# A change to a kernel

A Trainium2 kernel in raw Bass. Each change is traced through the code before it is run; then its result is given, and at the end why.

## The inputs

From the reference program:

~~~python
D_MODEL = 1024
BATCH = 1
SEQ = 256
DEPTH = 1
N_META = 16
BLOCK_Q = 128
EPS = 1e-6
MLA_HEADS = 8
MLA_Q_RANK = 256
MLA_KV_RANK = 256
MLA_NOPE_DIM = 64
MLA_ROPE_DIM = 32
MLA_V_DIM = 64
MLA_QK_DIM = MLA_NOPE_DIM + MLA_ROPE_DIM
ROPE_THETA = 10000.0
DIFF_HEADS = 4
DIFF_HEAD_DIM = 64
DIFF_V_DIM = 2 * DIFF_HEAD_DIM
DIFF_QK_WIDTH = DIFF_HEADS * 2 * DIFF_HEAD_DIM
DIFF_V_WIDTH = DIFF_HEADS * DIFF_V_DIM
NUM_BUCKETS = 32
MAX_DISTANCE = 128
_S1 = MLA_Q_RANK
_S2 = _S1 + MLA_KV_RANK
_S3 = _S2 + MLA_ROPE_DIM
_S4 = _S3 + DIFF_QK_WIDTH
_S5 = _S4 + DIFF_QK_WIDTH
IN_WIDTH = _S5 + DIFF_V_WIDTH
IN_SPLITS = (_S1, _S2, _S3, _S4, _S5)
MIX_WIDTH = MLA_HEADS * MLA_V_DIM + DIFF_V_WIDTH
PEER_HEADS = 8
PEER_N_KEYS = 128
PEER_N_EXPERTS = PEER_N_KEYS * PEER_N_KEYS
PEER_TOPK = 16
PEER_QUERY_DIM = 256
PEER_SUBKEY_DIM = PEER_QUERY_DIM // 2
PEER_CHUNK = 128
MEM_LEN = 256
HEAD_DIM = 64
CONV_CH = D_MODEL // 4
MOBA_WIDTH = D_MODEL // 2
GLA_WIDTH = D_MODEL // 4
def setup_inputs(seed=0):
    out = dict(first_inputs(seed))
    for name, value in second_inputs(seed + 1).items():
        if name != "x":
            out[name + "_2"] = value
    return out
def setup_inputs(seed=0):
    import zlib
    import numpy as np
    out = dict(_drawn_inputs(seed))
    spreads = {}
    factors = {'mla_q_norm': 5.27,
     'mla_kv_norm': 4.521,
     'mla_qk_norm_q': 5.222,
     'mla_qk_norm_k': 5.171,
     'sc_conv_b_2': 6.914,
     'gla_b_gate_2': 8.0,
     'gla_norm_g_2': 4.787,
     'norm_xattn_g_2': 8.0,
     'norm_mem_g_2': 8.0,
     'ffn_conv_b_2': 27.752,
     'norm_ffn_g_2': 8.0}
    for name, (base, spread) in spreads.items():
        noise = np.random.default_rng([zlib.crc32(name.encode()), seed]).standard_normal(out[name].shape)
        drawn = base * np.exp(spread * noise) if base else spread * noise
        out[name] = __import__('jax').numpy.asarray(drawn.astype(out[name].dtype))
    for name, factor in factors.items():
        out[name] = (out[name] * factor).astype(out[name].dtype)
    return out
~~~

## The kernel

This version passes the check below. Parts that the changes do not touch are left out, as marked.

~~~python
from contextlib import ExitStack
import math
import numpy as np
import concourse.bass as bass
from concourse import mybir
F32 = mybir.dt.float32
F32R = mybir.dt.float32r
BF16 = mybir.dt.bfloat16
U32 = mybir.dt.uint32
ALU = mybir.AluOpType
ACT = mybir.ActivationFunctionType
AX = mybir.AxisListType
P = 128
D = 1024
KT = D // P
NQ = 256
N_META = 16
NK = NQ + N_META
EPS = 1e-6
NEG = -1e30
RING = 4
LOADS_AHEAD = RING + 2
QK, NOPE, ROPE, HEADS = 96, 64, 32, 8
DH = 4
LAMBDA_INIT = 0.8 - 0.6 * math.exp(0.0)
BUCKETS, MAX_DIST = 32, 128
# ... lines 27 to 37 left out
B_IN = 0
# ... lines 39 to 60 left out
for _name, _n in (("ident", 128), ("iota", 128), ("blk64", 128), ("rot", QK), ("cos", NK), ("sin", NK),
                  ("mask", 2 * NK), ("bucket", LINE), ("rel", 2 * NQ), ("gmask", CHUNK), ("gblk", 256)):
# ... lines 63 to 73 stand in the diff
class At:
    def __init__(self, first, i=0, stride=0):
        self.first, self.i, self.stride = first, i, stride
    def plus(self, k):
        return At(self.first + k, self.i, self.stride)
    def mod(self, m):
        assert self.stride % m == 0
        return self.first % m
    def div(self, m):
        assert self.stride % m == 0
        return self.value(self.first // m, self.stride // m)
    def value(self, first=None, stride=None):
        first = self.first if first is None else first
        stride = self.stride if stride is None else stride
        return first + self.i * stride if stride else first
def build(nc, dram):
    ctx = ExitStack()
    with ctx:
# ... lines 92 to 94 left out
        def sem(name):
            if name not in sems:
                sems[name] = ctx.enter_context(nc.semaphore(name))
            return sems[name]
        raw = sb("raw", [P, RING, D])
        w_hi = sb("w_hi", [P, RING, D], F32R)
        w_lo = sb("w_lo", [P, RING, D], F32R)
# ... lines 102 to 104 left out
        kept = sb("kept", [P, N_CONSTS_KEPT])
        ones = sb("ones", [P, P])
        eps = sb("eps", [P, 8])
        kv_mem = sb("kv_mem", [P, RING, NQ])
        a_out = kv_mem
        route_t = sb("route_t", [P, 3, NQ])
# ... lines 111 to 116 stand in the diff
        def area(*shape, rows=P):
            size = int(np.prod(shape))
            a = big[0:rows, cursor[0]:cursor[0] + size]
            cursor[0] += size
            assert cursor[0] <= NKEYS * NQ, cursor[0]
# ... lines 122 to 125 left out
        sq = area(KT * NK)
        xf = area(KT * NK)
        rt = area(NK)
        rb = area(NK)
# ... lines 130 to 137 left out
        cst = area(N_CONSTS - N_CONSTS_KEPT)
        mem_t = res
        h_t = area(KT, NK)
        k_mem = kv_mem[:, 0:2, :]
        v_mem = kv_mem[:, 2:4, :]
        proj = area(9, NK)
        w_uq = area(2, HEADS * QK)
        w_ukv = area(2, HEADS * 128)
# ... lines 146 to 151 stand in the diff
        rope_a = acc_sb[0:QK, :].rearrange("p (h n) -> p h n", h=HEADS)
        scaled = work[:, :, :, :, :].rearrange("p a b c d -> p (a b c d)").bitcast(BF16)[:, 0:3072].rearrange(
            "p (g r a b) -> p g r a b", g=2, r=3, a=4)
        spare = work[:, :, :, :, :].rearrange("p a b c d -> p (a b c d)")
        v_mla = spare[:, 0:3 * 512].rearrange("p (t n) -> p t n", t=3)
# ... lines 157 to 163 left out
        head_of = area(HEADS * QK)
        map_of = area(2 * DH * 64)
        one_in = area(15)
        two_in = area(14)
        pair_in = area(14)
# ... lines 169 to 175 stand in the diff
        rope_sq = d_sq[NOPE:QK, DH * (NQ + NK):]
        bias = area(DH, 2, NK)
        rel_in = area(DH, rows=BUCKETS)
# ... lines 179 to 181 left out
        cursor[0] = common
# ... lines 183 to 199 left out
        cursor[0] = common
# ... lines 201 to 243 left out
        def pcol(name, k=0, rows=P):
            return par[0:rows, PARAMS[name][0] + k:PARAMS[name][0] + k + 1]
# ... lines 246 to 251 left out
        E_MODEL, E_QK, E_64, E_SUB, E_ONE = (eps[:, i:i + 1] for i in range(5))
# ... lines 253 to 256 left out
        def flat2(a):
            return a.rearrange("p a b -> p (a b)")
# ... lines 259 to 265 left out
        M_IN = 0
# ... lines 267 to 274 left out
        R_ATTN, R_MEM, R_PEER, R_MIX, R_XATTN, R_FFN, R_FINAL = range(7)
# ... lines 276 to 305 left out
        def key_tiles(u):
            at = 0
# ... lines 308 to 329 left out
            return sem(f"lo_{owner}"), n.value(before + 1, per)
        block = ctx.enter_context(nc.Block())
# ... lines 332 to 338 stand in the diff
            def next_load(n):
                if B_MEM <= n.first - RING < B_OUT:
                    sp.wait_ge(sem("block_used"), n.first - RING + 1)
                else:
                    sp.wait_ge(*rest_taken(n.plus(-RING)))
                load(n)
            def early(w):
                return (w // 2 if w % 2 else None) if w < 4 * PH else w - 2 * PH
            def store(c, m):
# ... lines 348 to 358 stand in the diff
            for k in range(B_BESIDE - B_EARLY):
                next_load(At(B_EARLY + LOADS_AHEAD + k))
                store(At(2 * PH + k), At(M_QUERY + 4 * PH + k + 1))
            with sp.Fori(0, EARLY_G // RING - 2) as i:
# ... lines 363 to 398 left out
        def _(pool):
            def lo(n):
                pool.wait_ge(sem("hi_done"), n.value(taken(n.first)))
# ... lines 402 to 404 left out
            def los(a, b):
                for n in range(a, b):
                    if lo_owner(n) == "pool":
                        lo(At(n))
            def norm_lo(r, T):
                for k in range(1, KT, 2):
                    pool.wait_ge(sem("rms_hi"), KT * (operands(r) - 1) + k + 1)
                    pool.tensor_tensor(x_k(1, k, T), xf[:, k * T:(k + 1) * T], x_k(0, k, T).bitcast(F32), ALU.subtract
                                       ).then_inc(sem("x_odd"), 1)
# ... lines 414 to 417 left out
                    pool.wait_ge(sem("rms_squares"), KT * r + k + 1)
# ... lines 419 to 424 left out
            def normalise(a, b):
                for u in range(a, b):
# ... lines 427 to 430 left out
                    for t in range(2):
                        s = scores_sb[:, u % 3, t, 0:seen(u, t)]
                        ins = pool.tensor_tensor(s, s, row_inv[:, u % 3, t:t + 1].to_broadcast([P, seen(u, t)]), ALU.mult)
                    ins.then_inc(sem("probs_normed"), 1)
            pool.memset(ones[:, :], 1.0).then_inc(sem("ones_set"), 1)
            for i, v in enumerate((EPS, QK * EPS, 64 * EPS, EPS / (1 - LAMBDA_INIT) ** 2, 1.0)):
                ins = pool.memset(eps[:, i:i + 1], v)
            ins.then_inc(sem("eps_set"), 1)
            pool.memset(one_in, 0.0)
            pool.memset(pair_in, 0.0)
# ... lines 441 to 452 stand in the diff
            pool.tensor_tensor(rope_a[:, :, 0:NQ], q_mla,
                               con("cos", QK, cst)[:, N_META:NK].unsqueeze(1).to_broadcast([QK, HEADS, NQ]),
                               ALU.mult).then_inc(sem("rope_cos"), 1)
            los(B_IN + 9, B_MEM)
            pool.wait_ge(sem("bias_loaded"), 16 * 2 * DH)
            pool.tensor_tensor(
                bias, bias, con("mask", at=cst).rearrange("p (t k) -> p t k", t=2).unsqueeze(1).to_broadcast([P, DH, 2, NK]),
                ALU.add).then_inc(sem("bias_ready"), 1)
# ... lines 461 to 486 left out
            pool.wait_ge(sem("x_odd"), KT // 2 * operands(R_XATTN))
# ... lines 488 to 492 left out
        def _(act):
# ... lines 494 to 497 left out
                    act.wait_ge(sem("block_used"), n.plus(1 - RING).value())
                act.activation(w_hi[:, s, :], raw[:, s, :], ACT.Copy).then_inc(sem("hi_done"), 1)
            ahead = [0]
            def his(upto):
                while ahead[0] < min(upto, N_BLOCKS):
                    if lo_owner(ahead[0]):
                        hi(At(ahead[0]))
                    ahead[0] += 1
            def evacuate(n, m, dst, rows=P, T=NQ, scale=1.0):
                act.wait_ge(sem("block_used"), n + 1)
                act.activation(dst, ps[0:rows, m % 2, 0:T], ACT.Copy, scale=scale).then_inc(sem("bank_free"), 1)
            def squares(src, k, T, n=1):
                act.activation(sq[:, k * T:(k + n) * T], src, ACT.Square).then_inc(sem("rms_squares"), n)
            def sqrt_table():
                act.activation(eps[:, 5:6], eps[:, 4:5], ACT.Sqrt)
# ... lines 513 to 544 stand in the diff
                    act.wait_ge(sem("line_stored"), 16 * h)
                act.activation(line[:, 0:LINE // 2], ps[:, 4, 0:LINE // 2], ACT.Copy)
                act.activation(line[:, LINE // 2:LINE], ps[:, 5, 0:LINE - LINE // 2], ACT.Copy).then_inc(sem("line_ready"), 1)
                act.wait_ge(sem("line_ready"), h + 1)
                act.dma_start(scratch[h, 0:P], line).then_inc(sem("line_stored"), 16)
            def evacuate_in(j):
                his(B_IN + j + 3)
                act.wait_ge(sem("block_used"), B_IN + j + 1)
                b = ps[:, (M_IN + j) % 2]
                if j == 4:
                    act.activation(rope_sq, b[NOPE:QK, 0:NK], ACT.Square)
                    ins = act.activation(rope_k, b[NOPE:QK, 0:NK], ACT.Copy, scale=pcol("qkk")[NOPE:QK])
                elif 5 <= j < 9:
                    act.activation(dq_sq[:, j - 5, :], b[:, N_META:NK], ACT.Square)
                    ins = act.activation(dqn[:, j - 5, :], b[:, N_META:NK], ACT.Copy, scale=pcol("dq"))
                elif 9 <= j < 13:
                    act.activation(dk_sq[:, j - 9, :], b[:, 0:NK], ACT.Square)
                    ins = act.activation(dkn[:, j - 9, :], b[:, 0:NK], ACT.Copy, scale=pcol("dk"))
                else:
                    ins = act.activation(proj[:, j if j < 4 else j - 8, :], b[:, 0:NK], ACT.Copy)
                ins.then_inc(sem("bank_free"), 1)
            def lat_squares(w):
                src, n = ((proj[:, 0:2, N_META:NK], NQ), (proj[:, 2:4, :], NK))[w]
                act.wait_ge(sem("bank_free"), M_IN + 2 * w + 2)
                act.activation(lat_sq[:, w * 2 * NQ:w * 2 * NQ + 2 * n].rearrange("p (a b) -> p a b", a=2), src,
                               ACT.Square).then_inc(sem("lat_squares"), 1)
# ... lines 571 to 578 stand in the diff
                act.activation(v_mla[0:rows, t, :], ps[0:rows, 2 + t % 2, :], ACT.Copy).then_inc(sem("v_ready"), 1)
            def k_out(w):
                act.wait_ge(sem("k_product"), w + 1)
                act.activation(sq[0:NOPE, 4 * w * NK:4 * (w + 1) * NK].rearrange("p (h n) -> p h n", h=4),
# ... lines 583 to 608 stand in the diff
            evacuate_in(6)
            act.wait_ge(sem("line_stored"), 16 * DH)
            for h in range(DH):
                for t in range(2):
# ... lines 613 to 618 stand in the diff
            evacuate_in(8)
            v_out(2)
            evacuate_in(9)
            k_out(0)
            evacuate_in(10)
# ... lines 624 to 626 left out
            act.activation(rk[0:8, 0, :], ps[0:8, 3, 0:NK], ACT.Sqrt, scale=1.0 / QK, bias=E_MODEL[0:8]).then_inc(sem("k_root"), 1)
            evacuate_in(12)
            act.wait_ge(sem("q_sum"), 1)
            for w, e in enumerate((E_QK, E_64)):
                at = q_sums + 16 * w
# ... lines 632 to 643 left out
                    act.wait_ge(sem("block_used"), B_MEM + j + 1)
# ... lines 645 to 652 left out
            def soft(u):
                act.wait_ge(sem("max_ready"), u + 1)
                kind, h = units[u]["kind"], units[u]["head"]
                for t in range(2):
# ... lines 657 to 659 left out
                    ins = act.activation(s, src, ACT.Exp, scale=rq[:, 0, t, h:h + 1] if kind == "mla" else 1.0,
                                         bias=row_max[:, u % 3, t:t + 1], accum_out=row_sum[:, u % 3, t:t + 1])
# ... lines 662 to 678 left out
                act.wait_ge(sem("block_used"), B_OUT2)
# ... lines 680 to 702 left out
            act.activation(sub_r, ps[0:8, 0, 0:NQ], ACT.Sqrt, scale=1.0 / (P * (1 - LAMBDA_INIT) ** 2),
                           bias=E_SUB[0:8]).then_inc(sem("sub_root"), 1)
# ... lines 705 to 711 left out
                act.wait_ge(sem("bank_free"), M_OUT + j + 1)
# ... lines 713 to 719 left out
                act.wait_ge(sem("block_used"), m.plus(B_QUERY - M_QUERY + 1).value())
                if c.first >= RING:
                    act.wait_ge(sem(f"early_stored{c.mod(RING)}"), c.div(RING) * 16)
                act.activation(a_out[:, c.mod(RING), :], ps[:, m.mod(2), 0:NQ], ACT.Gelu).then_inc(sem("bank_free"), 1)
# ... lines 724 to 752 left out
                act.wait_ge(sem("block_used"), d.value(B_PEER + max(2 * d.first, 1), 2 * d.stride))
# ... lines 754 to 768 left out
            act.wait_ge(sem("block_used"), B_IN2 - 3)
# ... lines 770 to 774 left out
            act.dma_start(cst2, dram["consts"][:, N_CONSTS_KEPT:]).then_inc(sem("cst2_loaded"), 16)
# ... lines 776 to 782 left out
            act.wait_ge(sem("block_used"), B_IN2 - 2)
# ... lines 784 to 802 left out
            for n in range(NCH):
                last = csum[:, CHUNK * n + CHUNK - 1:CHUNK * n + CHUNK]
                act.activation(e_end[:, CHUNK * n:CHUNK * n + CHUNK], csum[:, CHUNK * n:CHUNK * n + CHUNK], ACT.Exp,
                               scale=-1.0, bias=last)
# ... lines 807 to 809 left out
            act.wait_ge(sem("bank_free"), M_IN2 + 7)
# ... lines 811 to 832 left out
                act.wait_ge(sem("bank_free"), M_OUT2 + j + 1)
                squares(res[:, j, :], j, NQ)
            act.wait_ge(sem("block_used"), B_XQ)
# ... lines 836 to 843 left out
                act.wait_ge(sem("bank_free"), M_XO + b + 1)
# ... lines 845 to 850 left out
            def taps(p):
                for half, buf in enumerate((conv_a, conv_g)):
                    act.wait_ge(sem("bank_free"), p.value(M_FFN + 2 * p.first + half + 1, 2 * p.stride))
                    if half == 0 and p.first >= 2:
                        act.wait_ge(sem("act_used"), p.value(NKEYS + p.first - 1))
                    act.activation(buf[:, p.mod(2), :], up_out[:, half, p.mod(2), :], ACT.Identity, scale=pvar("cw", 6, 3 * half + 2, p),
                                   bias=pvar("cb", 2, half, p)).then_inc(sem("tap_done"), 1)
# ... lines 858 to 877 left out
            for f in range(2):
                at = slice(4 * f * NQ, 4 * (f + 1) * NQ)
                act.wait_ge(sem("rms_xf"), normed(R_FINAL) + 4 * f + 4)
# ... lines 881 to 883 left out
        def _(dve):
            steps = [0]
            def step(ins):
                steps[0] += 1
                ins.then_inc(sem("dve_step"), 1)
                dve.wait_ge(sem("dve_step"), steps[0])
            def lo(n):
                dve.wait_ge(sem("hi_done"), n.value(taken(n.first)))
# ... lines 892 to 895 left out
            def los(upto):
                while ahead[0] < min(upto, N_BLOCKS):
                    if lo_owner(ahead[0]) == "dve":
                        lo(At(ahead[0]))
                    ahead[0] += 1
            def norm(r, src, gain, T, operand=True):
                dve.wait_ge(sem("rms_root"), r + 1)
                step(dve.reciprocal(rb[:, 0:T], rt[:, 0:T]))
                def lower(k):
                    dve.wait_ge(sem("rms_hi"), KT * (operands(r) - 1) + k + 1)
                    dve.tensor_tensor(x_k(1, k, T), xf[:, k * T:(k + 1) * T], x_k(0, k, T).bitcast(F32), ALU.subtract
                                      ).then_inc(sem("x_even"), 1)
                for k in range(KT):
                    dve.scalar_tensor_tensor(out=xf[:, k * T:(k + 1) * T], in0=src[:, k, :], scalar=pcol(gain, k),
                                             in1=rb[:, 0:T], op0=ALU.mult, op1=ALU.mult).then_inc(sem("rms_xf"), 1)
                    if operand and k % 2:
                        lower(k - 1)
            def gained_lo(r, gain, tiles=range(KT)):
                for k in tiles:
                    dve.wait_ge(sem("rms_hi"), KT * (operands(r) - 1) + k + 1)
                    dve.scalar_tensor_tensor(out=x_k(1, k, NQ), in0=res[:, k, :], scalar=pcol(gain, k), in1=x_k(0, k, NQ).bitcast(F32),
                                             op0=ALU.mult, op1=ALU.subtract).then_inc(sem("x_odd" if k % 2 else "x_even"), 1)
            def inverse_root(r):
                dve.wait_ge(sem("rms_root"), r + 1)
                step(dve.reciprocal(rb[:, 0:NQ], rt[:, 0:NQ]))
# ... lines 921 to 926 stand in the diff
            l0 = PARAMS["lam"][0]
            dve.tensor_tensor(lam[0:64, 0:2], par[0:64, l0:l0 + 4:2], par[0:64, l0 + 1:l0 + 4:2], ALU.mult
                              ).then_inc(sem("lam_ready"), 1)
            dve.wait_ge(sem("windows_zero"), 1)
            dve.memset(one_in[:, 7:8], 1.0)
            dve.memset(pair_in[:, 6:8], 1.0)
            for a in range(2):
                ins = dve.memset(two_in[64 * a:64 * a + 64, 6 + a:7 + a], 1.0)
            ins.then_inc(sem("windows_set"), 1)
            dve.wait_ge(sem("kept_loaded"), 16)
# ... lines 937 to 952 stand in the diff
                    ins = dve.scalar_tensor_tensor(out=dst[:, k, :], in0=src[:, k, :], scalar=pcol(gain, k), in1=r,
                                                   op0=ALU.mult, op1=ALU.mult)
                ins.then_inc(sem("lat_ready"), 1)
            latent_norm(0)
# ... lines 957 to 962 stand in the diff
            dve.tensor_tensor(rope_kc, rope_k, con("cos", QK, cst)[NOPE:QK, :], ALU.mult).then_inc(sem("rope_kc_ready"), 1)
            los(B_IN + 10)
# ... lines 965 to 971 left out
            dve.tensor_tensor(q_mla, q_mla, rope_a[:, :, 0:NQ], ALU.add).then_inc(sem("q_ready"), 1)
# ... lines 973 to 984 left out
            def key_scale(w):
                at = slice(4 * w, 4 * w + 4)
# ... lines 987 to 1004 left out
            def soft_in(u):
# ... lines 1006 to 1024 left out
                if x["kind"] == "diff":
                    if u == U_DIFF:
                        dve.wait_ge(sem("bias_ready"), 1)
                    for t in range(2):
                        ins = dve.scalar_tensor_tensor(out=s[t], in0=src[t], scalar=rq[:, 1, t, 2 * h + x["map"]:2 * h + x["map"] + 1],
                                                       in1=bias[:, h, t, 0:seen(u, t)], op0=ALU.mult, op1=ALU.add)
                elif x["kind"] == "moba":
                    rel = con("rel", at=cst2).rearrange("p (t k) -> p t k", t=2)
                    for t in range(2):
                        ins = dve.scalar_tensor_tensor(out=s[t], in0=rel[:, t, 0:seen(u, t)], scalar=2.0 ** (-8.0 * (h + 1) / MH),
# ... lines 1035 to 1052 left out
            def combine(u):
                dve.wait_ge(sem("row_inverse"), u + 1)
                dve.wait_ge(sem("probs_normed"), u)
                for t in range(2):
                    n = seen(u, t)
                    s = scores_sb[:, u % 3, t, 0:n]
                    ins = dve.scalar_tensor_tensor(out=s, in0=s, scalar=row_inv[:, u % 3, t:t + 1], in1=scores_sb[:, (u - 1) % 3, t, 0:n],
# ... lines 1060 to 1117 left out
                dve.wait_ge(sem("block_used"), n + 1)
                dve.tensor_tensor(dst, ps[:, m % 2, 0:NQ], src, ALU.add).then_inc(sem("bank_free"), 1)
# ... lines 1120 to 1122 left out
            dve.wait_ge(sem("bank_free"), M_QUERY)
            norm(R_PEER, res, "ffn", NQ)
            def top16(src, rest_, vals, idx):
                for half in range(2):
                    at = slice(8 * half, 8 * half + 8)
# ... lines 1128 to 1137 left out
            for j in range(2 * PH):
# ... lines 1139 to 1141 left out
                if j % 2:
                    h = j // 2
                    dve.wait_ge(sem("key_scores_read"), j + 1)
                    for t in range(2):
                        ins = dve.tensor_tensor(cand[:, t, :].rearrange("p (a b) -> p a b", a=TOPK),
# ... lines 1147 to 1211 left out
                    dve.wait_ge(sem("block_used"), c.value(n, c.stride if c.first < EARLY else 2 * c.stride))
# ... lines 1213 to 1230 left out
                dve.wait_ge(sem("bank_free"), M_PEER - RING + 1 + c)
# ... lines 1232 to 1247 left out
            dve.wait_ge(sem("block_used"), B_IN2 - 3)
# ... lines 1249 to 1256 left out
                        dve.wait_ge(sem("block_used"), (B_IN2, N_BLOCKS)[r])
# ... lines 1258 to 1270 left out
                    dve.wait_ge(sem("block_used"), B_IN2 + k + 1)
                    dve.scalar_tensor_tensor(out=proj2[:, tile, :], in0=ps[:, (M_IN2 + k) % 2, 0:NQ],
                                             scalar=0.125 if 6 <= tile < 10 else 1.0, in1=rb[:, 0:NQ], op0=ALU.mult, op1=ALU.mult
                                             ).then_inc(sem("bank_free"), 1)
# ... lines 1275 to 1287 left out
            dve.wait_ge(sem("bank_free"), M_IN2 + 3)
# ... lines 1289 to 1300 left out
            for n in range(NCH - 1):
                dve.wait_ge(sem("gla_update"), n + 1)
                step(dve.tensor_tensor(upd[:, n, :], ps[:, 2 + n % 2, 0:256], con("gblk", at=cst2), ALU.mult))
                ins = dve.scalar_tensor_tensor(out=state[:, n + 1, :], in0=state[:, n, :], scalar=decay[:, n:n + 1],
# ... lines 1305 to 1324 left out
            dve.wait_ge(sem("bank_free"), M_IN2 + 17)
# ... lines 1326 to 1346 left out
            dve.wait_ge(sem("bank_free"), M_XQ)
# ... lines 1348 to 1351 left out
                dve.wait_ge(sem("block_used"), B_XQ + j + 1)
                dve.scalar_tensor_tensor(out=q_x[:, j, :], in0=ps[:, (M_XQ + j) % 2, 0:NQ], scalar=0.125, in1=rb[:, 0:NQ],
                                         op0=ALU.mult, op1=ALU.mult).then_inc(sem("bank_free"), 1)
# ... lines 1355 to 1358 left out
                dve.wait_ge(sem("block_used"), B_XO + b + 1)
                four = flat2(res[:, 4 * b:4 * b + 4, :])
                dve.tensor_tensor(four, banks(2 + 2 * b, 2), four, ALU.add).then_inc(sem("bank_free"), 1)
                los(B_FFN + 1)
                dve.wait_ge(sem("bank_free"), M_XO + b + 1)
# ... lines 1364 to 1366 left out
            def scale(p, half):
                done = B_FFN + 1 + half if p.first == 0 else B_FFN + 3 * p.first + half
                dve.wait_ge(sem("block_used"), p.value(done, 3 * p.stride))
                dve.tensor_tensor(up_out[:, half, p.mod(2), :], ps[:, half, 0:NQ], rb[:, 0:NQ], ALU.mult
                                  ).then_inc(sem("bank_free"), 1)
# ... lines 1372 to 1389 left out
                    dve.wait_ge(sem("block_used"), p.value(B_FFN + 3 * (p.first - 2) + 5, 3 * p.stride))
# ... lines 1391 to 1418 left out
        def _(pe):
            def parts(s, wa, wb, k_hi, k_lo):
                return ((w_hi[:, s, wa:wb], k_hi), (w_hi[:, s, wa:wb], k_lo), (w_lo[:, s, wa:wb], k_hi))
            def arrived(n):
                pe.wait_ge(*rest_taken(n))
            def project(n, m_bank, T=NQ, free=None, ready=None, tiles=range(KT), last=KT - 1):
                if 0 in tiles:
                    arrived(n)
                    if free is not None:
                        pe.wait_ge(*free)
                for k in tiles:
                    if ready is not None and ready(k) is not None:
                        pe.wait_ge(*ready(k))
                    for j, (w, x) in enumerate(parts(n.mod(RING), k * P, k * P + P, x_k(0, k, T), x_k(1, k, T))):
                        mm = pe.matmul(ps[:, m_bank, 0:T], w, x, start=(k == 0 and j == 0), stop=(k == last and j == 2))
                if last in tiles:
                    mm.then_inc(sem("block_used"), 1)
            def bank_free(m):
                return (sem("bank_free"), m - 1) if m >= 2 else None
# ... lines 1438 to 1441 left out
                pe.wait_ge(sem("rms_squares"), KT * r + k + 1)
                mm = pe.matmul(ps[:, bank, 0:T], ones[:, :], sq[:, k * T:(k + 1) * T], start=(k == 0), stop=(k == KT - 1))
                if k == KT - 1:
                    mm.then_inc(sem("rms_sum"), 1)
            def norm(r, T, bank=2):
                for k in range(KT):
                    norm_sum(r, k, T, bank)
            def operand(r):
                return lambda k: (sem("x_odd" if k % 2 else "x_even"), KT // 2 * (operands(r) - 1) + k // 2 + 1)
            def mixed(n, m, r, begun):
# ... lines 1452 to 1454 left out
                pe.wait_ge(sem("rms_squares"), KT * (r + 1))
                pe.matmul(ps[:, 2, 0:NQ], ones[:, :], sq[:, (KT - 1) * NQ:KT * NQ], start=False, stop=True
                          ).then_inc(sem("rms_sum"), 1)
# ... lines 1458 to 1461 left out
                return mm
            def keep_warm(n, bank):
# ... lines 1464 to 1474 stand in the diff
                for a, e, b in ((0, LINE // 2, 4), (LINE // 2, LINE, 5)):
                    mm = pe.matmul(ps[:, b, 0:e - a], rel_rep[:, h, :], con("bucket", BUCKETS, cst)[:, a:e], start=True, stop=True)
                mm.then_inc(sem("line_done"), 1)
            def latent_sum(w):
                n = (NQ, NK)[w]
# ... lines 1480 to 1487 stand in the diff
                    pe.wait_ge(sem("v_ready"), 1)
                for k in range(2):
                    mm = pe.matmul(ps[0:rows, 2 + t % 2, :], ckvn[:, k, P * t:P * t + rows], w_ukv[:, k, 512:1024],
                                   start=(k == 0), stop=(k == 1))
                mm.then_inc(sem("v_product"), 1)
            def keys(w):
                for h in range(4):
                    for k in range(2):
                        a = NOPE * (4 * w + h)
                        mm = pe.matmul(ps[0:NOPE, 4 + h, 0:NK], w_ukv[:, k, a:a + NOPE], ckvn[:, k, :], start=(k == 0), stop=(k == 1))
                mm.then_inc(sem("k_product"), 1)
            def key_spread(w):
                for h in range(4):
# ... lines 1501 to 1521 stand in the diff
            for h in range(HEADS):
                for k in range(2):
                    mm = pe.matmul(ps[0:QK, 4 + h // 2, (h % 2) * NQ:(h % 2 + 1) * NQ], w_uq[:, k, QK * h:QK * h + QK],
# ... lines 1525 to 1531 stand in the diff
            project_in(7)
            pe.wait_ge(sem("q_squares"), 1)
            spread(4, con("rot", QK, cst), flat2(q_mla), HEADS * NQ, QK).then_inc(sem("qk_turned"), 1)
            project_in(8)
# ... lines 1536 to 1552 left out
            for k in range(KT):
                project_in(12, range(k, k + 1))
                for t in range(2):
                    at = q_sums + 8 * t + k
                    pe.matmul(ps[:, 7, at:at + 1], xf[0:QK, k * NQ + P * t:k * NQ + P * t + P], ones[0:QK, 0:1], start=True, stop=True)
            for k in range(KT):
                project_in(13, range(k, k + 1))
                t, h = k // DH, k % DH
                at = q_sums + 16 + 8 * t + 2 * h
# ... lines 1562 to 1568 left out
            pe.wait_ge(sem("bank_free"), M_IN + 13)
# ... lines 1570 to 1593 left out
                        pe.wait_ge(sem("rms_xf"), KT * (R_MEM + 1))
# ... lines 1595 to 1600 left out
                        mm.then_inc(sem("block_used"), 1)
# ... lines 1602 to 1696 left out
            pe.wait_ge(sem("bank_free"), M_OUT)
# ... lines 1698 to 1720 left out
                    project(At(B_OUT + j), (M_OUT + j) % 2, NQ, (sem("bank_free"), M_OUT), heads_out if j == 0 else None, half)
# ... lines 1722 to 1726 left out
                pe.wait_ge(sem("bank_free"), M_QUERY + 2 * j + 1)
# ... lines 1728 to 1759 left out
                    project(At(B_BESIDE + j, i, RING), m.mod(2), NQ, (sem("bank_free"), m.plus(-1).value()))
# ... lines 1761 to 1772 left out
                mm.then_inc(sem("block_used"), 1)
# ... lines 1774 to 1781 left out
                mm.then_inc(sem("block_used"), 1)
            def turn_sums():
                for k in range(KT):
                    for t in range(2):
                        at = (k % 2) * NQ + P * t
# ... lines 1787 to 1810 left out
            pe.wait_ge(sem("bank_free"), M_PEER)
# ... lines 1812 to 1827 left out
            pe.wait_ge(sem("bank_free"), M_IN2 + 1)
# ... lines 1829 to 1832 left out
            pe.wait_ge(sem("bank_free"), M_IN2 + 5)
# ... lines 1834 to 1876 left out
            pe.wait_ge(sem("bank_free"), M_IN2 + 11)
# ... lines 1878 to 1884 left out
            pe.wait_ge(sem("bank_free"), M_IN2 + 19)
# ... lines 1886 to 1889 left out
            pe.wait_ge(sem("bank_free"), M_OUT2)
# ... lines 1891 to 1901 left out
            pe.wait_ge(sem("bank_free"), M_XQ + 1)
# ... lines 1903 to 1906 left out
            pe.wait_ge(sem("bank_free"), M_XO)
# ... lines 1908 to 1917 left out
                    mm.then_inc(sem("block_used"), 1)
# ... lines 1919 to 1928 left out
                    free = (sem("bank_free"), p.value(M_FFN + 2 * p.first - 1 + half, 2 * p.stride)) if p.first else None
# ... lines 1930 to 1987 left out
def layout(a):
    def lay(name):
        return np.asarray(a[name], np.float32)
    def tiles(w):
# ... lines 1992 to 2012 left out
    at = 0
# ... lines 2014 to 2060 left out
def kernel(**inputs):
# ... lines 2062 to 2065 left out
    dram = {name: nc.dram_tensor(name, a.shape, F32, kind="ExternalInput").ap() for name, a in arrays.items()}
    dram["out"] = nc.dram_tensor("out", (P, KT * NQ), F32, kind="ExternalOutput").ap()
# ... lines 2068 to 2070 left out
~~~

## The check

Each version is built for the chip and then run in the instruction-level simulator with its race detector on. The run must end, and the outputs must be finite and agree with the reference within bounds. A version can fail by a data race, a semaphore race, a deadlock, NaN or inf, wrong values, a read of memory that it has not written, or a refusal by the build. The simulator fills memory that was never written with NaN and refuses most reads of bytes that still belong to an earlier tile.

## Change 1, to the kernel above

~~~diff
--- before.py
+++ after.py
@@ -63,11 +63,15 @@
     CONSTS[_name] = (sum(n for _, n in CONSTS.values()), _n)
 N_CONSTS = sum(n for _, n in CONSTS.values())
 N_CONSTS_KEPT = 2 * 128
+Q_FULL = 21682
+UNDIVIDED_IN = 4
 def taken(n):
     return n + 1 if n < B_MEM else n + 1 - (B_OUT - B_MEM)
 def lo_owner(n):
     if B_MEM <= n < B_OUT:
         return None
+    if n == 0:
+        return "dve"
     if B_QUERY <= n < B_V + 2:
         return "pool"
     return "pool" if n % 2 == 0 else "dve"
@@ -111,6 +115,9 @@
         marks = route_t[:, :, :].rearrange("p a b -> p (a b)").bitcast(BF16).rearrange("p (m a b) -> p m a b", m=3, a=4)
         work = sb("work", [P, 2, 2, 4, P])
         h_op = sb("h_op", [P, 2, 2, NQ], F32R)
+        with nc.sbuf_tensor("before_q_full", [P, Q_FULL], F32):
+            with nc.sbuf_tensor("in_op", [P, 2, KT, NK], F32R) as in_op:
+                pass
         big = sb("big", [P, NKEYS * NQ])
         ps = ctx.enter_context(nc.psum_tensor("ps", [P, 8, 512], F32))
         cursor = [0]
@@ -146,6 +153,7 @@
         latent = area(2 * NQ + 2 * NK)
         cqn = latent[:, 0:2 * NQ].rearrange("p (a b) -> p a b", a=2)
         ckvn = latent[:, 2 * NQ:].rearrange("p (a b) -> p a b", a=2)
+        assert cursor[0] == Q_FULL
         q_full = area(HEADS, NQ)
         k_full = area(HEADS, NK)
         q_mla, k_mla = q_full[0:QK], k_full[0:QK]
@@ -169,7 +177,10 @@
         rq = area(2, 2, 8)
         rk = area(2, NK)
         mem_rt, mem_rb = acc_sb[:, 0:NQ], acc_sb[:, NQ:2 * NQ]
-        lat_sq = xf[:, 0:2 * NQ + 2 * NK]
+        lat_sq = spare[:, 0:2 * NQ + 2 * NK]
+        kept_mem = kv_mem[:, :, :].rearrange("p a b -> p (a b)")
+        lat_r = (kept_mem[:, 0:NQ], kept_mem[:, NQ:NQ + NK])
+        eps_r2 = kept_mem[:, NQ + NK:NQ + 2 * NK]
         d_sq = big[:, sq_begin:sq_begin + DH * (NQ + NK) + NK]
         dq_sq = d_sq[:, 0:DH * NQ].rearrange("p (a b) -> p a b", a=DH)
         dk_sq = d_sq[:, DH * NQ:DH * (NQ + NK)].rearrange("p (a b) -> p a b", a=DH)
@@ -332,7 +343,10 @@
         @block.sync
         def _(sp):
             sp.dma_start(par[:, :], dram["params"]).then_inc(sem("par_loaded"), 16)
-            sp.wait_ge(sem("h_loaded2"), 16)
+            for c in range(2, 4):
+                at = slice(2 * c * NK, 2 * (c + 1) * NK)
+                sp.dma_start(flat2(h_t)[:, at], dram["h_t"][:, at]).then_inc(sem(f"h_loaded{c}"), 16)
+            sp.wait_ge(sem("h_loaded0"), 16)
             def load(n):
                 sp.dma_start(raw[:, n.mod(RING), :], dram["blocks"][bass.ds(n.value(), 1)].rearrange("a p c -> p (a c)")
                              ).then_inc(sem(f"raw_loaded{n.mod(RING)}"), 16)
@@ -348,11 +362,22 @@
                 sp.wait_ge(sem("bank_free"), m.value())
                 sp.dma_start(early_store[bass.ds(c.value(), 1)].rearrange("a p t -> p (a t)"), a_out[:, c.mod(RING), :]
                              ).then_inc(sem(f"early_stored{c.mod(RING)}"), 16)
-            for j in range(RING):
-                load(At(j))
-            sp.dma_start(flat2(mem_t[:, :, :]), dram["mem_t"]).then_inc(sem("mem_loaded"), 16)
+            load(At(0))
+            sp.wait_ge(sem("h_loaded3"), 16)
+            load(At(1))
+            sp.dma_start(kept[:, :], dram["consts"][:, 0:N_CONSTS_KEPT]).then_inc(sem("kept_loaded"), 16)
+            sp.dma_start(rel_in, dram["rel_bias"]).then_inc(sem("rel_loaded"), 16)
+            load(At(2))
+            sp.dma_start(cst, dram["consts"][:, N_CONSTS_KEPT:]).then_inc(sem("cst_loaded"), 16)
+            load(At(3))
             for n in range(RING, B_EARLY + LOADS_AHEAD):
                 next_load(At(n))
+                if n == RING:
+                    sp.dma_start(flat2(w_uq), dram["w_uq"]).then_inc(sem("wu_loaded"), 16)
+                if n == RING + 1:
+                    sp.dma_start(flat2(w_ukv), dram["w_ukv"]).then_inc(sem("wu_loaded"), 16)
+                if n == RING + 2:
+                    sp.dma_start(flat2(mem_t[:, :, :]), dram["mem_t"]).then_inc(sem("mem_loaded"), 16)
                 w = n - LOADS_AHEAD - B_QUERY
                 if w >= 0 and early(w) is not None:
                     store(At(early(w)), At(M_QUERY + w + 1))
@@ -441,12 +466,13 @@
             pool.memset(head_of, 0.0)
             pool.memset(map_of, 0.0)
             pool.memset(flat2(rk), 0.0)
-            pool.memset(flat2(q_full), 0.0)
-            pool.memset(flat2(k_full), 0.0)
             pool.memset(two_in, 0.0).then_inc(sem("windows_zero"), 1)
-            los(B_IN, B_IN + 1)
+            los(B_IN, B_IN + 5)
             norm_lo(R_ATTN, NK)
-            los(B_IN + 1, B_IN + 9)
+            los(B_IN + 5, B_IN + 9)
+            pool.wait_ge(sem("block_used"), UNDIVIDED_IN)
+            pool.memset(flat2(q_full)[QK:P], 0.0)
+            pool.memset(flat2(k_full)[QK:P], 0.0)
             pool.wait_ge(sem("cst_loaded"), 16)
             pool.wait_ge(sem("rms_xf"), KT * (R_MEM + 1))
             pool.wait_ge(sem("q_raw"), 1)
@@ -513,32 +539,30 @@
             def root(r, T, bank=2):
                 act.wait_ge(sem("rms_sum"), r + 1)
                 act.activation(rt[:, 0:T], ps[:, bank, 0:T], ACT.Sqrt, scale=1.0 / D, bias=E_MODEL).then_inc(sem("rms_root"), 1)
-            def norm_hi(r, T, n):
+            def norm_hi(r, T, n, tiles=range(KT)):
                 if n:
                     act.wait_ge(sem("block_used"), n)
-                for k in range(KT):
+                for k in tiles:
                     act.wait_ge(sem("rms_xf"), normed(r) + k + 1)
                     act.activation(x_k(0, k, T), xf[:, k * T:(k + 1) * T], ACT.Copy).then_inc(sem("rms_hi"), 1)
             def gained_hi(r, gain, tiles):
                 for k in tiles:
                     act.activation(x_k(0, k, NQ), res[:, k, :], ACT.Copy, scale=pcol(gain, k)).then_inc(sem("rms_hi"), 1)
-            for c in range(4):
+            for c in range(2):
                 at = slice(2 * c * NK, 2 * (c + 1) * NK)
                 act.dma_start(flat2(h_t)[:, at], dram["h_t"][:, at]).then_inc(sem(f"h_loaded{c}"), 16)
-            act.dma_start(kept[:, :], dram["consts"][:, 0:N_CONSTS_KEPT]).then_inc(sem("kept_loaded"), 16)
-            act.dma_start(rel_in, dram["rel_bias"]).then_inc(sem("rel_loaded"), 16)
             act.wait_ge(sem("eps_set"), 1)
             sqrt_table()
             act.wait_ge(sem("par_loaded"), 16)
             for c in range(4):
                 act.wait_ge(sem(f"h_loaded{c}"), 16)
+                for k in range(2 * c, 2 * c + 2):
+                    act.activation(in_op[:, 0, k, :], h_t[:, k, :], ACT.Copy, scale=pcol("attn", k)).then_inc(sem("in_hi"), 1)
+                if c == 1:
+                    his(1)
+            his(2)
+            for c in range(4):
                 squares(flat2(h_t)[:, 2 * c * NK:2 * (c + 1) * NK], 2 * c, NK, 2)
-            root(R_ATTN, NK)
-            his(2)
-            act.dma_start(cst, dram["consts"][:, N_CONSTS_KEPT:]).then_inc(sem("cst_loaded"), 16)
-            act.dma_start(flat2(w_uq), dram["w_uq"]).then_inc(sem("wu_loaded"), 16)
-            act.dma_start(flat2(w_ukv), dram["w_ukv"]).then_inc(sem("wu_loaded"), 16)
-            norm_hi(R_ATTN, NK, 0)
             def line_out(h):
                 act.wait_ge(sem("line_done"), h + 1)
                 if h:
@@ -571,8 +595,7 @@
             def lat_root(w):
                 n = (NQ, NK)[w]
                 act.wait_ge(sem("lat_sum"), w + 1)
-                act.activation((rt, rb)[w][:, 0:n], ps[:, 2 + w, 0:n], ACT.Sqrt, scale=1.0 / 256,
-                               bias=E_MODEL).then_inc(sem("lat_root"), 1)
+                act.activation(lat_r[w], ps[:, 2 + w, 0:n], ACT.Sqrt, scale=1.0 / 256).then_inc(sem("lat_root"), 1)
             def v_out(t):
                 rows = min(P, NK - P * t)
                 act.wait_ge(sem("v_product"), t + 1)
@@ -583,26 +606,29 @@
                                ps[0:NOPE, 4:8, 0:NK], ACT.Square)
                 act.activation(k_mla[0:NOPE, 4 * w:4 * w + 4, :], ps[0:NOPE, 4:8, 0:NK], ACT.Copy,
                                scale=pcol("qkk")[0:NOPE]).then_inc(sem("k_raw"), 1)
+            evacuate_in(0)
+            evacuate_in(1)
+            his(B_IN + 5)
+            lat_squares(0)
+            root(R_ATTN, NK)
+            act.wait_ge(sem("rms_root"), R_ATTN + 1)
+            act.activation(eps_r2, rt, ACT.Square, scale=math.sqrt(2 * EPS)).then_inc(sem("eps_r2"), 1)
+            norm_hi(R_ATTN, NK, 0, range(0, 3))
+            evacuate_in(2)
+            norm_hi(R_ATTN, NK, 0, range(3, 6))
+            lat_root(0)
+            evacuate_in(3)
+            lat_squares(1)
+            norm_hi(R_ATTN, NK, 0, range(6, 8))
+            line_out(0)
+            line_out(1)
+            evacuate_in(4)
+            lat_root(1)
+            line_out(2)
+            line_out(3)
+            evacuate_in(5)
             act.wait_ge(sem("mem_loaded"), 16)
             squares(flat2(mem_t[:, :, :]), 0, NQ, KT)
-            act.wait_ge(sem("x_even"), KT // 2)
-            act.wait_ge(sem("x_odd"), KT // 2)
-            evacuate_in(0)
-            line_out(0)
-            evacuate_in(1)
-            lat_squares(0)
-            line_out(1)
-            act.wait_ge(sem("rms_sum"), R_MEM + 1)
-            act.activation(mem_rt, ps[:, 3, 0:NQ], ACT.Sqrt, scale=1.0 / D, bias=E_MODEL).then_inc(sem("rms_root"), 1)
-            evacuate_in(2)
-            lat_root(0)
-            line_out(2)
-            evacuate_in(3)
-            lat_squares(1)
-            line_out(3)
-            evacuate_in(4)
-            lat_root(1)
-            evacuate_in(5)
             act.wait_ge(sem("q_product"), 1)
             act.activation(flat2(q_mla), banks(4, 4)[0:QK, :], ACT.Copy, scale=pcol("qkq", rows=QK)).then_inc(sem("q_raw"), 1)
             act.activation(xf[0:QK, 0:HEADS * NQ], banks(4, 4)[0:QK, :], ACT.Square).then_inc(sem("q_squares"), 1)
@@ -613,6 +639,8 @@
                     start = FAR - N_META - P * t
                     src = skewed[h, start:start + P * (LINE - 1)].rearrange("(p j) -> p j", j=LINE - 1)[:, 0:NK]
                     act.dma_start(bias[:, h, t, :], src).then_inc(sem("bias_loaded"), 16)
+            act.wait_ge(sem("rms_sum"), R_MEM + 1)
+            act.activation(mem_rt, ps[:, 3, 0:NQ], ACT.Sqrt, scale=1.0 / D, bias=E_MODEL).then_inc(sem("rms_root"), 1)
             evacuate_in(7)
             v_out(0)
             v_out(1)
@@ -921,6 +949,17 @@
             dve.wait_ge(sem("par_loaded"), 16)
             for c in range(4):
                 dve.wait_ge(sem(f"h_loaded{c}"), 16)
+                for k in range(2 * c, 2 * c + 2):
+                    dve.wait_ge(sem("in_hi"), k + 1)
+                    dve.scalar_tensor_tensor(out=in_op[:, 1, k, :], in0=h_t[:, k, :], scalar=pcol("attn", k),
+                                             in1=in_op[:, 0, k, :].bitcast(F32), op0=ALU.mult, op1=ALU.subtract).then_inc(sem("in_lo"), 1)
+                if c == 2:
+                    los(1)
+            los(2)
+            dve.wait_ge(sem("rms_squares"), KT)
+            step(dve.tensor_tensor(sq[:, 0:4 * NK], sq[:, 0:4 * NK], sq[:, 4 * NK:8 * NK], ALU.add))
+            dve.tensor_tensor(sq[:, 0:2 * NK], sq[:, 0:2 * NK], sq[:, 2 * NK:4 * NK], ALU.add).then_inc(sem("squares_folded"), 1)
+            los(4)
             norm(R_ATTN, h_t, "attn", NK)
             dve.wait_ge(sem("rel_loaded"), 16)
             dve.tensor_copy(rel_rep, rel_in.unsqueeze(2).to_broadcast([BUCKETS, DH, P])).then_inc(sem("rel_ready"), 1)
@@ -937,16 +976,9 @@
             for a, n in ((head_of, QK), (map_of, 64)):
                 ins = dve.tensor_copy(a[0:8].rearrange("p (h n) -> p h n", h=8), ident[0:8, 0:8].unsqueeze(2).to_broadcast([8, 8, n]))
             ins.then_inc(sem("heads_set"), 1)
-            los(B_IN + 4)
-            dve.wait_ge(sem("rms_root"), R_MEM + 1)
-            step(dve.reciprocal(mem_rb, mem_rt))
-            for k in range(KT):
-                ins = dve.scalar_tensor_tensor(out=mem_t[:, k, :], in0=mem_t[:, k, :], scalar=pcol("mem", k), in1=mem_rb,
-                                               op0=ALU.mult, op1=ALU.mult)
-            ins.then_inc(sem("rms_xf"), KT)
             def latent_norm(w):
                 src, dst, n, gain = ((proj[:, 0:2, N_META:NK], cqn, NQ, "qn"), (proj[:, 2:4, :], ckvn, NK, "kvn"))[w]
-                r = (rt, rb)[w][:, 0:n]
+                r = lat_r[w]
                 dve.wait_ge(sem("lat_root"), w + 1)
                 step(dve.reciprocal(r, r))
                 for k in range(2):
@@ -957,6 +989,12 @@
             los(B_IN + 6)
             latent_norm(1)
             los(B_IN + 8)
+            dve.wait_ge(sem("rms_root"), R_MEM + 1)
+            step(dve.reciprocal(mem_rb, mem_rt))
+            for k in range(KT):
+                ins = dve.scalar_tensor_tensor(out=mem_t[:, k, :], in0=mem_t[:, k, :], scalar=pcol("mem", k), in1=mem_rb,
+                                               op0=ALU.mult, op1=ALU.mult)
+            ins.then_inc(sem("rms_xf"), KT)
             dve.wait_ge(sem("bank_free"), M_IN + 5)
             dve.wait_ge(sem("cst_loaded"), 16)
             dve.wait_ge(sem("q_product"), 1)
@@ -1464,11 +1502,29 @@
                 for _ in range(n):
                     pe.matmul(ps[:, bank, 0:P], ones[:, :], ones[:, :], start=True, stop=True)
             pe.wait_ge(sem("ones_set"), 1)
-            norm(R_ATTN, NK)
-            keep_warm(20, 5)
+            keep_warm(34, 5)
             def project_in(j, tiles=range(KT)):
                 n, m = B_IN + j, M_IN + j
-                project(At(n), m % 2, NK, bank_free(m), operand(R_ATTN) if j == 0 else None, tiles)
+                project(At(n), m % 2, NK, bank_free(m), operand(R_ATTN) if j == UNDIVIDED_IN else None, tiles)
+            def undivided_in(j):
+                n, m = At(B_IN + j), M_IN + j
+                if j == 0:
+                    pe.wait_ge(sem("hi_done"), 1)
+                else:
+                    arrived(n)
+                if bank_free(m) is not None:
+                    pe.wait_ge(*bank_free(m))
+                out, s = ps[:, m % 2, 0:NK], n.mod(RING)
+                for k in range(KT):
+                    if j == 0:
+                        pe.wait_ge(sem("in_lo"), k + 1)
+                    for part in range(2):
+                        pe.matmul(out, w_hi[:, s, k * P:k * P + P], in_op[:, part, k, :], start=(k == 0 and part == 0), stop=False)
+                if j == 0:
+                    arrived(n)
+                for k in range(KT):
+                    mm = pe.matmul(out, w_lo[:, s, k * P:k * P + P], in_op[:, 0, k, :], start=False, stop=(k == KT - 1))
+                mm.then_inc(sem("block_used"), 1)
             def relative_line(h):
                 if h:
                     pe.wait_ge(sem("line_ready"), h)
@@ -1480,8 +1536,9 @@
                 pe.wait_ge(sem("lat_squares"), w + 1)
                 for k in range(2):
                     a = w * 2 * NQ + k * n
-                    mm = pe.matmul(ps[:, 2 + w, 0:n], ones[:, :], lat_sq[:, a:a + n], start=(k == 0), stop=(k == 1))
-                mm.then_inc(sem("lat_sum"), 1)
+                    pe.matmul(ps[:, 2 + w, 0:n], ones[:, :], lat_sq[:, a:a + n], start=(k == 0), stop=False)
+                pe.wait_ge(sem("eps_r2"), 1)
+                pe.matmul(ps[:, 2 + w, 0:n], ones[:, :], eps_r2[:, NK - n:NK], start=False, stop=True).then_inc(sem("lat_sum"), 1)
             def values(t):
                 rows = min(P, NK - P * t)
                 if t == 2:
@@ -1501,21 +1558,23 @@
                     a = QK * (4 * w + h)
                     mm = pe.matmul(ps[0:QK, 4 + h, 0:NK], head_of[:, a:a + QK], rk[:, 0, :], start=True, stop=True)
                 mm.then_inc(sem("k_spread"), 1)
-            project_in(0)
+            undivided_in(0)
+            undivided_in(1)
+            pe.wait_ge(sem("squares_folded"), 1)
+            for k in range(2):
+                mm = pe.matmul(ps[:, 2, 0:NK], ones[:, :], sq[:, k * NK:(k + 1) * NK], start=(k == 0), stop=(k == 1))
+            mm.then_inc(sem("rms_sum"), 1)
+            undivided_in(2)
+            latent_sum(0)
+            undivided_in(3)
             pe.wait_ge(sem("rel_ready"), 1)
             pe.wait_ge(sem("cst_loaded"), 16)
             relative_line(0)
-            project_in(1)
+            project_in(4)
             relative_line(1)
-            norm(R_MEM, NQ, bank=3)
-            project_in(2)
+            latent_sum(1)
             relative_line(2)
-            latent_sum(0)
-            project_in(3)
             relative_line(3)
-            project_in(4)
-            pe.wait_ge(sem("rms_root"), R_MEM + 1)
-            latent_sum(1)
             pe.wait_ge(sem("wu_loaded"), 32)
             pe.wait_ge(sem("lat_ready"), 1)
             pe.wait_ge(sem("line_ready"), DH)
@@ -1525,7 +1584,10 @@
                                    cqn[:, k, :], start=(k == 0), stop=(k == 1))
             mm.then_inc(sem("q_product"), 1)
             project_in(5)
+            pe.wait_ge(sem("lat_root"), 2)
+            norm(R_MEM, NQ, bank=3)
             project_in(6)
+            pe.wait_ge(sem("rms_root"), R_MEM + 1)
             pe.wait_ge(sem("lat_ready"), 2)
             values(0)
             values(1)
~~~

### Trace

1. The hunks in order:
- Constants: `Q_FULL = 21682`, `UNDIVIDED_IN = 4`; block 0's `lo` moves from pool to dve.
- `in_op` [P,2,8,272] F32R is placed behind a temporary `before_q_full`; both are released before `big`.
- An assert ties `cursor[0]` to Q_FULL at `q_full`.
- `lat_sq` moves from `xf` to `spare`. `lat_r` and `eps_r2` are views of `kv_mem`.
- SP loads h_t chunks 2 and 3, then blocks, kept, rel, cst, w_uq, w_ukv and mem_t in a new order.
- Pool: the q_full/k_full memsets cover rows 96:128 only, after `block_used` 4. `los` is split at 5.
- ACT: `norm_hi` takes tiles; `in_hi` copies come first; squares come later; `lat_root` loses its bias.
- ACT sequence: root, `eps_r2`, `norm_hi` and line work are interleaved with the evacuations. The memory root comes after evacuation 6.
- DVE: `in_lo`, folding of squares (`squares_folded`), and the memory norm later.
- PE: `undivided_in` for 0..3 (banks 0, 1), an R_ATTN sum of two matmuls in bank 2, a third term in `latent_sum` (banks 2, 3), and the memory norm after projection 5.

2. Does `in_op` land on bytes in use? It holds 2*8*272 = 4352 words. `q_full` plus `k_full` hold 2048 + 2176 = 4224, so the last 128 words (more if the allocator pads) fall past `k_full`. The areas allocated directly after it are among lines left out, so their owner cannot be named. Pool's rows 96:128 of both wait on `block_used` 4, PE's last `in_op` read. ACT's `q_mla` write waits on `q_product`, which PE issues later still. These overlays close; the tail stays open.

3. Do the removed zeros matter? ACT writes all of `flat2(q_mla)`, rows 0:96, from four banks. `k_out` writes rows 0:64 of `k_mla`; its rope rows are written in omitted lines. Rows 96:128 are still zeroed, and the later pool `rope_cos` and `bias_ready` instructions follow those memsets on each core. No printed line shows a fault.

4. Does the start deadlock? SP waits on `h_loaded0` from ACT's unconditional DMA, loads block 0, waits on its own `h_loaded3`, and loads block 1. ACT makes in_hi 1..4, `his(1)`, in_hi 5..8, `his(2)`. DVE at c == 2 does in_lo 5, 6 and then `los(1)`, needing `hi_done` 1; then `los(2)` needs 2. PE block 0 waits on `hi_done` 1, in_lo 1..8 and the dve `lo`. `next_load(4)` waits for block 0's `lo`. The body that counts owners in `rest_taken` is partly left out. Nothing printed forms a cycle.

5. Are the folded squares right? Four calls add 2 each, so `rms_squares` reaches 8. DVE adds tiles 4..7 onto 0..3 with a `step`, then 2..3 onto 0..1. PE sums two tiles after `squares_folded`. The sum covers all eight.

6. Is the latent algebra right? With r = rt, `eps_r2` is 2*EPS*r². Ones over 128 rows make 256*EPS*r², and scale 1/256 leaves EPS*r². The latent is undivided by r, so x/sqrt(mean(x²)+EPS*r²) is the same norm. The slice `NK - n:NK` for n = 256 skips the 16 meta columns, as `proj[..., N_META:NK]` does. Values close.

7. Are the new scratch views large enough? `kv_mem` has 1024 words per partition; 256 + 272 + 272 = 800. `spare` has 2048 and `lat_sq` takes 1056. `v_mla` overwrites it only after `values`, which follows both latent sums on PE. Closed.

8. Bank 2 now. ACT order after evacuation 1:
`his(B_IN + 5)`, `lat_squares(0)`, `root(R_ATTN, NK)`, then `eps_r2`.
`root` waits on `rms_sum` 1 and reads `ps[:, 2, 0:272]`. PE order: the R_ATTN sum into `ps[:, 2, 0:NK]`, `undivided_in(2)`, `latent_sum(0)`. The latter begins `pe.wait_ge(sem("lat_squares"), w + 1)`, value 1, and then issues `pe.matmul(ps[:, 2 + w, 0:n], ...start=(k == 0)...)` into bank 2. What tells PE that `root` has read the bank?

9. `lat_squares` 1 is raised by the ACT instruction before `root`, so it proves nothing about `root`. `pe.wait_ge(sem("eps_r2"), 1)` would prove it, since `eps_r2` follows `rms_root`, but it stands after the k = 0 and k = 1 matmuls. The waits in between come from `undivided_in(2)`: `arrived(At(2))` is pool's first `lo`, which depends on `hi_done` 3 from evacuation 0; `bank_free(2)` asks for 1, raised by evacuation 0. Both precede `root` on ACT. The `rms_sum` edge runs from PE to ACT, the other way.

10. Could queue order or time replace the edge? The 24 matmuls of block 2 probably give ACT time, but that is no dependency. The Trainium skill's PSUM page says that engines touching one bank and quadrant must be guarded by semaphore, and that a collision raises an error and can corrupt the read. If ACT is late, `start=True` overwrites the sum before the root is taken, and R_ATTN scales are wrong. The earlier order had this guard: `latent_sum(0)` came after projection 0, whose `operand(R_ATTN)` waits depended on that root.

11. Bank 3: `latent_sum(1)` is its first use; the memory norm waits on `lat_root` 2; `values(1)` comes after `rms_root` 2. For bank 2, `values(0)` is covered by `lat_ready` 2. These close, so bank 2 is the single gap.

12. Does the later order deadlock? ACT's squares of mem_t need evacuation 5, which PE feeds before the memory norm. The memory root needs evacuation 6, which PE feeds before waiting on `rms_root` 2. DVE waits for that root after `los(8)`, whose block 7 `hi` is made in evacuation 5. It proceeds.

13. Weighing: legality, algebra and progress close as far as printed. The tail of `in_op` is only a possibility. The unordered pair, ACT's `root(R_ATTN)` read of bank 2 against the first matmul of PE's `latent_sum(0)`, follows from printed lines on every schedule. The forecast is that the race detector reports it.

Verdict before the run: it fails with a data race (chance of passing: 8 in 100).

### Result

The version failed with a data race.

~~~text
PsumBankConflict: PSUM bank conflict (core 0): PE WRITE(ps) and the earlier Activation READ(ps) both use PSUM bank 2, partitions 0-31, and nothing orders them: the earlier instruction is Activation instruction #24 and engine PE is only synchronized with Activation instructions through #23.
Prior Instruction I-900 : ACT Activation wait:S[rms_sum]>=1 out=[dt.float32@big_set+4352:[[32768, 128], [1, 272]]] in=[dt.float32@ps_set+1024:[[4096, 128], [1, 272]], dt.float32@eps_set:[[8, 128], [1, 1]], 0.0009765625, 0] func=ActivationFunctionType.Sqrt  update:S[rms_root]++1
Current Instruction I-4358 :  PE Matmult wait:S[lat_squares]>=1 out=[dt.float32@ps_set+1024:[[4096, 128], [1, 256]]] in=[dt.float32@work_set:[[2048, 128], [1, 256]], dt.float32@ones_set:[[128, 128], [1, 128]]] start_tensor_calc=True stop_tensor_calc=False tile_size=(128, 128) tile_position=(0, 0) 
~~~

## Trying a fix

Steps 8 to 10 found this fault. PE's current matmul, waiting on `lat_squares` 1, writes bank 2 over Activation #24, the `root(R_ATTN, NK)` read; PE knows Activation only through #23. The `eps_r2` wait must precede `latent_sum`'s first matmul, covering every bank write there.

~~~diff
--- before.py
+++ after.py
@@ -1535,8 +1535,8 @@
                 n = (NQ, NK)[w]
                 pe.wait_ge(sem("lat_squares"), w + 1)
+                pe.wait_ge(sem("eps_r2"), 1)
                 for k in range(2):
                     a = w * 2 * NQ + k * n
                     pe.matmul(ps[:, 2 + w, 0:n], ones[:, :], lat_sq[:, a:a + n], start=(k == 0), stop=False)
-                pe.wait_ge(sem("eps_r2"), 1)
                 pe.matmul(ps[:, 2 + w, 0:n], ones[:, :], eps_r2[:, NK - n:NK], start=False, stop=True).then_inc(sem("lat_sum"), 1)
             def values(t):
~~~

ACT raises `eps_r2` only after waiting on `rms_root` 1, so the moved wait orders the bank 2 read before PE's overwrite. No count or space changes. The wait already stood before the third matmul and ACT needs neither of the first two to reach it, so no new cycle arises. The remaining risk is a fault hidden so far, in the tail of `in_op` or in the reordered memory norm, whose left-out neighbours cannot be checked; a pass is more likely. Chance of passing: 84 in 100.

The patched version failed with a data race.

~~~text
RaceCondition: Serialization hazard (Pool instruction with Q7 core 6 writing SBUF partitions 96-111 then Pool instruction with Q7 core 0 writing SBUF partitions 96-111): the earlier instruction is Pool instruction #25 and engine Pool is only synchronized with Pool instructions through #23 when the current instruction issues; two Q7 cores both reading, or both writing, the same 16 SBUF partitions at the same time can corrupt data and hang the Pool engine (seen on trn2 hardware). Make the Pool engine wait for the earlier instruction's completion before it issues the current one.
Earlier instruction:
I-610 :  PL TensorTensor wait:S[hi_done]>=9 out=[dt.float32r@w_lo_set:[[4096, 128], [1, 1024]]] in=[dt.float32@raw_set:[[4096, 128], [1, 1024]], dt.float32@w_hi_set:[[4096, 128], [1, 1024]]] op=AluOpType.subtract  update:S[lo_pool]++1
Current instruction:
[cut]
~~~

### A second try, on top of the first

The first fault no longer shows; another that it hid does: Pool against Pool on partitions 96-111. The earlier #25, waiting on `hi_done` 9, is block 8's `lo`, where core 6 writes those partitions. The current message is cut, but the next printed writes are the `[QK:P]` memsets, which start at partition 96, so their core 0 takes 96-111. The change set this off by narrowing the memsets and placing them behind `los(B_IN + 5, B_IN + 9)`; `block_used` 4 does not cover block 8. Pool must wait for its own `lo_pool` count, which `rest_taken(At(B_IN + 8))` likely gives. The same slip lies behind the memsets: `rope_cos` covers rows 0:96 only, so core 6 may start the next full-height `lo` while core 0 still zeroes row 96. Pool must also wait for both memsets.

~~~diff
--- before.py
+++ after.py
@@ -472,6 +472,8 @@
             los(B_IN + 5, B_IN + 9)
             pool.wait_ge(sem("block_used"), UNDIVIDED_IN)
-            pool.memset(flat2(q_full)[QK:P], 0.0)
-            pool.memset(flat2(k_full)[QK:P], 0.0)
+            pool.wait_ge(*rest_taken(At(B_IN + 8)))
+            pool.memset(flat2(q_full)[QK:P], 0.0).then_inc(sem("rows_zero"), 1)
+            pool.memset(flat2(k_full)[QK:P], 0.0).then_inc(sem("rows_zero"), 1)
+            pool.wait_ge(sem("rows_zero"), 2)
             pool.wait_ge(sem("cst_loaded"), 16)
             pool.wait_ge(sem("rms_xf"), KT * (R_MEM + 1))
~~~

The first wait completes block 8's `lo` before core 0 touches partition 96; the second completes both memsets before a later Pool instruction maps those partitions to core 6. Both wait only on Pool instructions already issued, so they add no cycle. The risks are the left-out count in `rest_taken`, one more semaphore, and a further hidden fault in the reordered memory norm or left-out lines. A pass remains likelier than not. Chance of passing: 80 in 100.

The patched version passed the check.

The run confirms both repairs together in the simulator; the patched version was not run on a chip. The patch cures both faults. It gives up overlap between PE's first two latent matmuls and ACT's root and `eps_r2`, and between Pool's cores around the memsets. The first try said that the `eps_r2` wait must come first; for bank 2 a wait for `rms_root` 1 before the first matmul would do, with the `eps_r2` wait left where it was. `rest_taken` stands on left-out lines, though PE's `arrived` uses it likewise. The failing run named only block 8's `lo` and a later Pool instruction whose text is cut. The first memset is the next Pool instruction in the code, and its start at partition 96 gives core 0 the partitions that the message names. The hazard behind the memsets is read from the code; no run reported it or tested the `rows_zero` wait alone.

## Why change 1 failed

For bank 2 the PSUM page of the Trainium skill decides: two engines on one bank and quadrant need a semaphore, and the hardware does not arbitrate. Before the change `latent_sum(0)` stood behind projections whose operands depended on the root.

The runs showed a second fault. The skill's GPSIMD page says that consecutive Pool instructions are not a barrier between the Q7 cores. The cores are counted from the start partition of the operand, so an instruction that starts at row 96 gives those rows to other cores than one that starts at row 0. Before the change both memsets started at row 0, as every `lo` does, so each core kept its own partitions.

A chip can be harmed too if ACT is late: a collision raises an error and spoils the read, or the write replaces the sum before the root is taken (not run). The Pool hazard is real on trn2 as well.

The trace in hindsight. Steps 8 and 9 decided the first fault, and both hold. Recounted: 4352 against 4224 words, 800 of 1024, 1056 of 2048, `hi_done` 3 from `his(3)`, and the factor 256*EPS.

The trace missed the second fault. Step 3 looked at the same memsets and said "No printed line shows a fault". It relied on each core keeping its order, but a start at `QK` moves rows 96:128 to cores 0 and 1, while the full-height `lo` before it uses cores 6 and 7 there. Step 13 then let legality "close as far as printed".

Step 2 left the last 128 words of `in_op` open on left-out lines, and steps 3 and 4 leaned on left-out lines too. The failing runs do not settle these; the pass of the patched version, which keeps the same `in_op` placement and start order, speaks for the simulator only.

To carry over. When a PSUM bank is reused after work is reordered and nothing else orders the two engines there, check that the first matmul into the bank, not only the last one, waits, directly or through a chain of waits, on a semaphore raised by the other engine's read or by a later compute instruction or drain of that engine; one raised by the instruction before that read does not cover it. When a Pool operand's start partition changes, check which Q7 core now owns each partition, and look at the Pool instructions before and after it. Where one of them gives the same partitions to another core, both read or both write them, and nothing else orders the two, put a wait for completion between them.
